# A change to a kernel

A Trainium2 kernel in raw Bass. Each change is traced through the code before it is run; then its result is given, and at the end why.

## The inputs

From the reference program:

~~~python
D_MODEL = 1024
BATCH = 1
SEQ = 256
DEPTH = 2
N_HEADS_MLA = 8
MLA_QK_NOPE = 64
MLA_QK_ROPE = 32
MLA_V = 64
MLA_Q_RANK = 768
MLA_KV_RANK = 256
MLA_QK = MLA_QK_NOPE + MLA_QK_ROPE
N_HEADS_SB = 8
SB_HEAD = 64
N_HEADS_MOBA = 8
MOBA_HEAD = 64
MOBA_BLOCK = 256
MOBA_TOPK = 3
MOBA_Q_CHUNK = 32
Q_BLOCK = 128
ROPE_THETA = 500000.0
PARTIAL_ROPE_DIM = MOBA_HEAD // 4
D_FF = 4 * D_MODEL
N_BRANCH = 3
EPS = 1e-6
NEG_INF = -1e30
W_MLA = N_HEADS_MLA * MLA_V
W_SB = N_HEADS_SB * SB_HEAD
W_MOBA = N_HEADS_MOBA * MOBA_HEAD
IN_SPLITS = (MLA_Q_RANK, MLA_KV_RANK, MLA_QK_ROPE, 3 * W_SB, 3 * W_MOBA, N_BRANCH * D_MODEL)
D_IN = sum(IN_SPLITS)
SPLIT_POINTS = [int(v) for v in np.cumsum(IN_SPLITS)[:-1]]
GRID_W = 64
CTX_LEN = 256
D_MIX = D_MODEL
W_F = D_MIX // 4
W_ATT = D_MIX // 4
W_CONV = D_MIX // 4
W_POOL = D_MIX // 4
HEAD_DIM = 64
N_HEADS = W_ATT // HEAD_DIM
N_KV_HEADS = N_HEADS // 2
GQA = N_HEADS // N_KV_HEADS
KV_DIM = N_KV_HEADS * HEAD_DIM
F_HEADS = 4
def setup_inputs(seed=0):
    out = dict(first_inputs(seed))
    for name, value in second_inputs(seed + 1).items():
        if name != "x":
            out[name + "_2"] = value
    return out
def setup_inputs(seed=0):
    import zlib
    import numpy as np
    out = dict(_drawn_inputs(seed))
    spreads = {}
    factors = {'norm1_g': 4.847,
     'q_norm_g': 8.0,
     'kv_norm_g': 8.0,
     'final_norm_g': 2.745,
     'ctx_2': 6.793,
     'b_mod_2': 2.819,
     'q_gain_2': 28.794,
     'k_gain_2': 29.594,
     'conv_b_2': 43.37,
     'pool_scale_2': 4.818}
    for name, (base, spread) in spreads.items():
        noise = np.random.default_rng([zlib.crc32(name.encode()), seed]).standard_normal(out[name].shape)
        drawn = base * np.exp(spread * noise) if base else spread * noise
        out[name] = __import__('jax').numpy.asarray(drawn.astype(out[name].dtype))
    for name, factor in factors.items():
        out[name] = (out[name] * factor).astype(out[name].dtype)
    return out
~~~

## The kernel

This version passes the check below. Parts that the changes do not touch are left out, as marked.

~~~python
from contextlib import ExitStack
import numpy as np
import concourse.bass as bass
from concourse import mybir
F32 = mybir.dt.float32
F32R = mybir.dt.float32r
BF16 = mybir.dt.bfloat16
I32 = mybir.dt.int32
ACT = mybir.ActivationFunctionType
ALU = mybir.AluOpType
AX_X = mybir.AxisListType.X
LN_EXP = "natural_log_exp_and_others"
P = 128
D = 1024
# ... lines 15 to 17 left out
DEPTH = 2
# ... lines 19 to 23 left out
CW = 256
RAW = 5
CHUNK_RING = 3
SPLIT = 2
SLOT = KT * CW
# ... lines 29 to 34 left out
MLA_SCALE = 1.0 / float(np.sqrt(QK))
HEAD_SCALE = 1.0 / 8.0
SBQ, SBK, SBV, QL, CKV, KPE = 0, 2, 4, 6, 9, 10
MBQ, MBK, MBV, UQ, UKV = 11, 13, 15, 17, 21
GB, WSB, GC, WMB, GA, WMLA, WOUT, FF = 22, 26, 28, 32, 34, 38, 40, 44
FF_ORDER = [("up", 0), ("up", 1), ("down", 0), ("up", 2), ("down", 1), ("up", 3), ("down", 2), ("down", 3)]
FF_STEPS = [(kind, q, c) for kind, q in FF_ORDER for c in range(4)]
N_CHUNKS = FF + len(FF_STEPS)
PAIR_STEP = [6, 8, 10, 12, 17, 19, 21, 23, 25, 27, 29, 31]
PAIR_LAG = 2
SB, MB, MLA = range(3)
N_NEXT = 8
# ... lines 47 to 49 left out
ADA_STEPS = (0, 1, 2, 3, 4, 6, 8, 9, 17, 18, 19, 20, 22, 23, 25, 26)
NEXT_STEPS = (29, 30, 31, 32, 33, 35, 36, 38)
MOD_STEPS = (0, 2, 4, 6, 9, 11, 13, 15, 18, 20, 22, 24)
UNIT_STEP = {("ada", n): j for n, j in enumerate(ADA_STEPS)}
UNIT_STEP.update({("next", n): j for n, j in enumerate(NEXT_STEPS)})
UNIT_STEP.update({("mod2", n): FF + j for n, j in enumerate(MOD_STEPS)})
UNITS = sorted(UNIT_STEP, key=UNIT_STEP.get)
def group_of(unit):
    kind, n = unit
    return ("mod2", n // 4) if kind == "mod2" else ("ada", 1 + n // 8) if kind == "ada" else ("next", 0)
GROUPS = list(dict.fromkeys(group_of(u) for u in UNITS))
# ... lines 61 to 67 stand in the diff
R_NEXT = R_MOD2 + N_MOD2
N_ROWS = R_NEXT + 2 * N_NEXT
GROUP_COLS = 16
def is_down(j):
    return j >= FF and FF_STEPS[j - FF][0] == "down"
def is_out(j):
    return WSB <= j < GC or WMB <= j < GA or WMLA <= j < WOUT
def units_of(j):
# ... lines 76 to 79 left out
    return 2 if is_out(j) else 1
RING = [sum(units_of(i) for i in range(j)) for j in range(N_CHUNKS + 1)]
DONE = [sum(max(1, units_of(i)) for i in range(j)) for j in range(N_CHUNKS + 1)]
# ... lines 83 to 85 left out
K_IDENT, K_ONES, K_TRI, K_BLK, K_PAST, K_NEG = (i * P for i in range(6))
# ... lines 87 to 118 left out
class Links:
    def __init__(self, engine, sem):
        self.engine, self.sem, self.n = engine, sem, 0
    def __call__(self, instruction):
        self.n += 1
        instruction.then_inc(self.sem, 1)
        self.engine.wait_ge(self.sem, self.n)
# ... lines 126 to 135 left out
class Memory:
# ... lines 137 to 142 left out
    def sem(self, name):
        s = self.stack.enter_context(self.nc.semaphore(f"{self.tag}_{name}"))
        self.sems.append(s)
# ... lines 146 to 156 left out
def start_program(nc, a, keep):
    with ExitStack() as stack:
# ... lines 159 to 161 left out
        ada = m.sb("ada", [P, N_NEXT, SLOT])
# ... lines 163 to 186 left out
        with nc.Block() as block:
            @block.sync
            def _(sp):
                sp.dma_start(k[:], a["consts1"]).then_inc(const_in, 16)
                sp.dma_start(x_tok[:], a["x"].rearrange("b (t p) d -> p (b t) d", p=P)).then_inc(x_in, 16)
                for v, src in enumerate((a["c"][0], a["c_2"][0], a["c_ctx_2"])):
                    sp.dma_start(c_rows[v * KT:(v + 1) * KT, :], src.rearrange("(k p) -> k p", p=P)).then_inc(c_in, 16)
                sp.dma_start(c_rows[3 * KT:3 * KT + 2 * N_NEXT, :],
                             a["b_ada"][0, 0:N_NEXT * CW].rearrange("(k p) -> k p", p=P)).then_inc(c_in, 16)
                sp.dma_start(pos_i[:], a["positions"]).then_inc(pos_in, 16)
                for g in range(N_NEXT):
                    sp.dma_start(ada[:, g], a["w_ada"][0, g * P:(g + 1) * P, 0:SLOT]).then_inc(ada_in[g], 16)
# ... lines 199 to 224 left out
            def _(act):
# ... lines 226 to 229 left out
                act.activation(c_exp[:], c_ps[:, 0:3 * KT], ACT.Exp, scale=-1.0).then_inc(c_expd, 1)
# ... lines 231 to 236 left out
                act.activation(half[:], ang[:], ACT.Sin, scale=0.5).then_inc(sin_ready, 1)
# ... lines 238 to 278 left out
def first_layers(nc, a, keep):
    with ExitStack() as stack:
        m = Memory(nc, stack, "first")
        raw = [m.sb(f"raw{i}", [P, SLOT]) for i in range(RAW)]
# ... lines 283 to 310 left out
        gate = m.sb("gate", [P, KT, S])
# ... lines 312 to 338 left out
        raw_in = [m.sem(f"raw_in{i}") for i in range(RAW + 1)]
        evacuated = [m.sem(f"evacuated{i}") for i in range(2)]
        hi_made, lo_made, half_used, unit_done = (m.sem(n) for n in ("hi_made", "lo_made", "half_used", "unit_done"))
        cols_turned, cols_ready, unit_summed, rows_copied, columns_done, group_kept, mod_read, mod2_kept = (
            m.sem(n) for n in ("cols_turned", "cols_ready", "unit_summed", "rows_copied", "columns_done", "group_kept",
# ... lines 344 to 349 left out
        scores_done, second_done, values_done = (m.sem(n) for n in ("scores_done", "second_done", "values_done"))
# ... lines 351 to 354 left out
        gate_ready, merge_added, merged_hi, merged_ready = (
            m.sem(n) for n in ("gate_ready", "merge_added", "merged_hi", "merged_ready"))
        ff_hi_made, ff_ready = m.sem("ff_hi_made"), m.sem("ff_ready")
        act_link, dve_link = m.sem("act_link"), m.sem("dve_link")
        k = keep.consts
        ident, ones = k[:, K_IDENT:K_IDENT + P], k[:, K_ONES:K_ONES + P]
        tri, past = k[:, K_TRI:K_TRI + P], k[:, K_PAST:K_PAST + P]
        eps_col = k[:, K_COL + COL_EPS:K_COL + COL_EPS + 1]
        one_col = k[:, K_ONES:K_ONES + 1]
# ... lines 364 to 378 stand in the diff
                around_moba = UNIT_STEP[kind, i] < MBQ or UNIT_STEP[kind, i] >= FF
                buffer = CHUNK_RING + UNITS.index((kind, i)) % (3 if around_moba else 2)
            place[kind, i] = buffer, len(came[buffer])
            before[kind, i] = came[buffer][-1] if came[buffer] else None
            came[buffer].append((kind, i))
        def shape_of(j):
            if j == KPE:
                return KT, QK
            if UQ <= j < UKV:
                return Q_RANK // P, 2 * QK
            if j == UKV:
                return KV_RANK // P, 1024
            if is_out(j):
                return 4, 512
            return KT, CW
        def source_of(j):
            if j < QL:
                return "w_in", 0, C_SB + j * CW
            if j < KPE:
                return "w_in", 0, C_QL + (j - QL) * CW
            if j == KPE:
                return "w_in", 0, C_KPE - HD
            if j < UQ:
                return "w_in", 0, C_MB + (j - MBQ) * CW
            if j < UKV:
                return "w_uq", 0, (j - UQ) * 2 * QK
            if j == UKV:
                return "w_ukv", 0, 0
            for name, first, gates in (("w_o_sb", WSB, 1), ("w_o_moba", WMB, 2), ("w_o_mla", WMLA, 0)):
                if first - 4 <= j < first:
                    return "w_in", 0, C_GATE + gates * D + (j - first + 4) * CW
                if first <= j < first + 2:
                    return name, 0, (j - first) * 512
            if j < FF:
                return "w_out", 0, (j - WOUT) * CW
            kind, q, c = FF_STEPS[j - FF]
            return ("w_ff1", 0, q * D + c * CW) if kind == "up" else ("w_ff2", q * D, c * CW)
        def view(t, j):
            nk, nc_ = shape_of(j)
            return t[:, 0:nk * nc_].rearrange("p (k c) -> p k c", k=nk)
        def half_columns(j, half):
            nk, nc_ = shape_of(j)
            n = nk // 2 * nc_
            return slice(half * n, half * n + n)
        def split_ahead(split, j, half):
            if j + SPLIT < N_CHUNKS:
# ... lines 425 to 427 left out
                if half or early:
                    split(j + SPLIT, half)
        def landed(engine, item):
            buffer, n = place[item]
            engine.wait_ge(raw_in[buffer], 16 * (n + 1))
        def norms_before(j):
# ... lines 434 to 439 stand in the diff
            engine.wait_ge(evacuated[u % 2], u // 2 + 1)
        def pair_stage(j):
            return [(n, s) for s in (2, 1, 0) for n, at in enumerate(PAIR_STEP) if at + s * PAIR_LAG == j]
        def qkv(branch):
            return {SB: (sb_q, sb_k, sb_v), MB: (mb_q, mb_k, mb_v), MLA: (mla_q, mla_k, mla_v)}[branch]
        ropes = {KPE: (kpe[64:96, :].rearrange("p (a t) -> p a t", a=1), 64, 96, "mla", SWAP_MLA)}
# ... lines 446 to 452 left out
            t = {("mla", 0): keep.cos_mla, ("mla", 1): keep.sin_mla, ("mb", 0): keep.cos_mb,
                 ("mb", 1): keep.sin_mb}[kind, which]
            return t[lo:hi, :].rearrange("p (a t) -> p a t", a=1).broadcast_to([hi - lo, n, S])
        with nc.Fori(0, DEPTH) as layer:
            with nc.Block() as block:
# ... lines 458 to 489 stand in the diff
                            rows_in, 16)
# ... lines 491 to 498 stand in the diff
                        for t in range(nk):
                            if 2 * t in (0, nk):
                                pe.wait_ge(lo_made, 2 * j + 1 + (t > 0))
                            if first is not None:
                                pe.wait_ge(*first(t))
                            for n, (out, still, moving) in enumerate(outs):
# ... lines 505 to 508 left out
                                last = pe.matmul(out, still[1](t), moving[0](t), start=False,
                                                 stop=stop and t == nk - 1, skip_group_check=True)
                            if frees and 2 * t + 2 == nk:
                                last.then_inc(half_used, 1)
                        return last
                    def row_unit(unit):
                        kind, i = unit
                        members = GROUP_UNITS[group_of(unit)]
                        landed(pe, unit)
                        if unit == members[0]:
                            pe.wait_ge(group_kept, GROUPS.index(group_of(unit)))
                            pe.wait_ge(ssq_used, norms_before(UNIT_STEP[unit]))
                        w = raw[place[unit][0]]
                        if kind == "mod2":
# ... lines 523 to 525 left out
                        row_products(pe, rows_ps[:], keep.c_mod if kind == "mod2" else keep.c_ada, tiles,
                                     unit == members[0], unit == members[-1]).then_inc(unit_summed, 1)
                    def group_columns(n):
                        kind, i = GROUPS[n]
                        pe.wait_ge(rows_copied, n + 1)
                        sel = K_SEL + 4 if kind == "mod2" else K_SEL
# ... lines 532 to 540 left out
                    def latent_squares(norm):
                        lo, hi = (0, 6) if norm == NORM_Q else (6, 8)
                        for t in range(lo, hi, 2):
                            wait_evacuated(pe, RING[QL + t // 2])
# ... lines 545 to 549 left out
                    def scores(n):
                        branch, pair = n // 4, n % 4
                        q, kk, _ = qkv(branch)
                        if pair == 0:
                            for j in {SB: range(QL), MB: range(MBV, UQ), MLA: ()}[branch]:
                                wait_evacuated(pe, RING[j])
                            if branch == MB:
                                pe.wait_ge(rope_done, rope_no[MBV - 1] + 1)
                            if branch == MLA:
                                for e in range(6):
                                    wait_evacuated(pe, RING[UKV] + e)
# ... lines 561 to 600 left out
                    def values(n):
# ... lines 602 to 613 left out
                        last.then_inc(values_done, 1)
# ... lines 615 to 620 left out
                    def two(bank):
# ... lines 622 to 626 left out
                    def chunk(j):
# ... lines 628 to 638 left out
                        elif UQ <= j < UKV:
                            pe.wait_ge(lat_ready, 6)
                            by_features(j, two(bank_of(u))[0:QK], w, (lat_hi, lat_lo), 6, QK).then_inc(unit_done, 1)
# ... lines 642 to 664 left out
                        else:
# ... lines 666 to 670 left out
                            by_features(j, two(bank_of(u)), w, h, KT, first=first).then_inc(unit_done, 1)
# ... lines 672 to 690 left out
                def _(act):
                    link = Links(act, act_link)
                    def split(j, half):
# ... lines 694 to 700 left out
                        act.activation(w_hi[j % SPLIT][:, c], raw[j % CHUNK_RING][:, c], ACT.Copy).then_inc(
                            hi_made, 1)
                    def squares(norm):
                        for t in range(0, KT, 2):
                            if norm == NORM2:
                                wait_evacuated(act, RING[WOUT + t // 2])
                            act.activation(sq[:, t:t + 2, :], keep.x[:, t:t + 2, :], ACT.Square).then_inc(sq_ready, 1)
                    def rstd_start(norm, dim):
                        act.wait_ge(ssq_done, norm + 1)
                        link(act.activation(rstd[:], ssq, ACT.Ln, bias=eps_col, scale=1.0 / dim))
                        act.activation(rstd[:], rstd[:], ACT.Exp, scale=-0.5).then_inc(rstd_guess, 1)
                    def h_high(n):
                        for t in range(KT):
                            act.wait_ge(full_ready, 8 * n + t + 1)
                            shift = mod[:, 24 * n + t:24 * n + t + 1]
                            act.activation(h_hi[:, t, :], full[:, t, :], ACT.Identity, bias=shift).then_inc(
                                h_hi_made, 1)
                    def latent_high(norm):
                        lo, hi = (0, 6) if norm == NORM_Q else (6, 8)
                        act.wait_ge(lat_scaled, norm - NORM_Q + 1)
                        for t in range(lo, hi):
                            act.activation(lat_hi[:, t, :], lat[:, t, :], ACT.Copy,
                                           scale=cols[:, R_QN + t:R_QN + t + 1]).then_inc(lat_hi_made, 1)
                    def after_scores(n):
                        if n // 4 == SB:
# ... lines 726 to 731 left out
                            for i in range(2):
                                act.activation(z_soft[i], z_soft[i], ACT.Ln, bias=one_col).then_inc(z_ready, 1)
# ... lines 734 to 740 left out
                    def after_second(n):
                        for i in range(2):
                            if n // 4 == SB:
                                act.wait_ge(arg_ready, 2 * n + i + 1)
                                act.activation(prob_t[i][:], prob_t[i][:], ACT.Exp).then_inc(arg_exp, 1)
# ... lines 746 to 748 left out
                    def after_values(n):
                        act.wait_ge(values_done, n + 1)
                        act.activation(o_hi[n // 4][:, n % 4, :], o_bank[:, 0:S], ACT.Copy).then_inc(o_hi_made, 1)
                    def evacuate(j):
                        if is_out(j) or WOUT <= j < FF or is_down(j):
                            return
                        for e in range(units_of(j)):
                            u = RING[j] + e
                            act.wait_ge(unit_done, DONE[j] + e + 1)
                            done, bank = evacuated[u % 2], dense[u % 2]
                            two = bank[:].rearrange("p (m t) -> p m t", m=2)
                            if j < SBV:
                                dst = (sb_q if j < SBK else sb_k)[:, 2 * (j % 2):2 * (j % 2) + 2, :]
                                act.activation(dst, two, ACT.Copy,
                                               scale=HEAD_SCALE if j < SBK else 1.0).then_inc(done, 1)
                            elif j in (SBV, SBV + 1, MBV, MBV + 1):
                                v, c = (sb_v, j - SBV) if j < QL else (mb_v, j - MBV)
                                act.activation(v[:, :, c * CW:(c + 1) * CW], two, ACT.Copy).then_inc(done, 1)
                            elif j == KPE:
                                act.activation(kpe[64:96, :], bank[64:96, 0:S], ACT.Copy).then_inc(done, 1)
                            elif j < KPE:
                                t = 2 * (j - QL)
                                act.activation(lat[:, t:t + 2, :], two, ACT.Copy)
                                act.activation(sq[:, t:t + 2, :], two, ACT.Square).then_inc(done, 1)
                            elif j < MBV:
                                act.activation(ropes[j][0], two, ACT.Copy,
                                               scale=HEAD_SCALE if j < MBK else 1.0).then_inc(done, 1)
                            elif j < UKV:
                                act.activation(mla_q[0:QK, 2 * (j - UQ):2 * (j - UQ) + 2, :], two[0:QK], ACT.Copy,
                                               scale=MLA_SCALE).then_inc(done, 1)
                            elif j == UKV and e < 4:
                                act.activation(mla_k[0:HD, 2 * e:2 * e + 2, :], two[0:HD], ACT.Copy).then_inc(done, 1)
                            elif j == UKV:
                                act.activation(mla_v[:, e - 4, :], bank[:], ACT.Copy).then_inc(done, 1)
                            elif j < WOUT:
# ... lines 784 to 790 stand in the diff
                                wait_evacuated(act, u)
                                if n >= 2:
                                    act.wait_ge(ff_ready, n - 1)
                                act.activation(relu_sq[n % 2], relu[n % 2], ACT.Square)
                                if c == 0 and q >= 2:
                                    act.wait_ge(unit_done, DONE[DOWN_END[q - 2]])
                                act.activation(ff_hi[q % 2][:, 2 * c:2 * c + 2, :], relu[n % 2],
                                               ACT.Square).then_inc(ff_hi_made, 1)
                    def copy_rows(n):
                        act.wait_ge(unit_summed, UNITS.index(GROUP_UNITS[GROUPS[n]][-1]) + 1)
# ... lines 801 to 806 left out
                    rstd_start(NORM1, D)
# ... lines 808 to 813 left out
                    for j in range(N_CHUNKS):
                        if j == FF:
                            squares(NORM2)
                            rstd_start(NORM2, D)
# ... lines 818 to 829 left out
                                latent_high(NORM_Q + i)
                        if WMLA <= j < WOUT:
                            for e in range(2):
                                t = 4 * (j - WMLA) + 2 * e
                                act.wait_ge(merge_added, 4 + 2 * (j - WMLA) + e + 1)
                                act.activation(h_hi[:, t:t + 2, :], merged[:, t:t + 2, :], ACT.Copy).then_inc(
# ... lines 836 to 842 stand in the diff
                            pool.wait_ge(rope_swapped, rope_no[j] + 1)
                            pool.tensor_tensor(t, t, table(kind, 0, lo, hi, n), ALU.mult).then_inc(rope_cos, 1)
                            pool.wait_ge(rope_cos, rope_no[j] + 1)
                        if j == SPREAD_STEP:
                            pool.wait_ge(values_done, 4)
                            pool.wait_ge(rope_done, rope_no[KPE] + 1)
# ... lines 849 to 851 left out
                        if WMB <= j < GA or WMLA <= j < WOUT:
                            for e in range(2):
                                t = 4 * (j % 2) + 2 * e
                                wait_evacuated(pool, RING[j] + e)
                                pool.tensor_tensor(merged[:, t:t + 2, :], merged[:, t:t + 2, :], gated[:, t:t + 2, :],
                                                   ALU.add).then_inc(merge_added, 1)
                @block.vector
                def _(dve):
                    link = Links(dve, dve_link)
                    def split(j, half):
                        dve.wait_ge(hi_made, 2 * j + half + 1)
                        c = half_columns(j, half)
                        dve.tensor_tensor(w_lo[j % SPLIT][:, c], raw[j % CHUNK_RING][:, c],
                                          w_hi[j % SPLIT][:, c].bitcast(F32), ALU.subtract).then_inc(lo_made, 1)
                    def keep_group(n):
                        kind, g = GROUPS[n]
                        dve.wait_ge(columns_done, n + 1)
                        if kind == "mod2":
                            dve.wait_ge(mod2_kept, 1)
                            picked = group_ps.rearrange("p (b h v) -> p h b v", b=4, h=2)
                            kept = keep.mod2[:, DEPTH - 1, 8 * g:8 * g + 8, :].rearrange("p (h b) v -> p h b v", h=2)
                            bias = cols[:, R_MOD2 + 8 * g:R_MOD2 + 8 * g + 8].rearrange("p (h b) -> p h b", h=2)
                            for v in range(2):
                                last = dve.tensor_tensor(kept[:, :, :, v], picked[:, :, :, v], bias, ALU.add)
                        else:
                            at, out = (R_NEXT, keep.mod_next[:]) if kind == "next" else (
# ... lines 878 to 881 left out
                    def rstd_end(norm, dim):
                        dve.wait_ge(rstd_guess, norm + 1)
                        dve.tensor_scalar(var[:], ssq, 1.0 / dim, EPS, ALU.mult, ALU.add).then_inc(ssq_used, 1)
# ... lines 885 to 892 left out
                    def norm_x(n, norm):
# ... lines 894 to 902 left out
                        else:
                            dve.wait_ge(group_kept, GROUPS.index(("ada", 2)) + 1)
# ... lines 905 to 934 left out
                    def rope(j):
                        t, lo, hi, kind, swap = ropes[j]
                        n, no = t.shape[1], rope_no[j]
                        wait_evacuated(dve, RING[j])
# ... lines 939 to 943 left out
                        dve.tensor_tensor(t, t, other, ALU.add).then_inc(rope_done, 1)
                        dve.wait_ge(rope_done, no + 1)
                    def after_scores(n):
                        if n // 4 == SB:
                            for i in range(2):
                                dve.wait_ge(z_ready, 2 * n + i + 1)
                                link(dve.scalar_tensor_tensor(out=prob[i][:], in0=s_bank[i][:, 0:384], scalar=0.0,
                                                              in1=z_soft[i], op0=ALU.max, op1=ALU.add))
# ... lines 952 to 959 left out
                        for i in range(2):
                            dve.wait_ge(exp_ready, 2 * (n - 4) + i + 1)
                            link(dve.reciprocal(rsum[:, i, :], psums[:, i, :]))
# ... lines 963 to 975 left out
                                              ALU.mult).then_inc(prob_t_ready, 1)
                    def after_values(n):
                        dve.wait_ge(o_hi_made, n + 1)
                        o = o_hi[n // 4][:, n % 4, :]
                        dve.tensor_tensor(o_lo[n // 4][:, n % 4, :], o_bank[:, 0:S], o.bitcast(F32),
                                          ALU.subtract).then_inc(o_ready, 1)
# ... lines 982 to 993 stand in the diff
                            for e in range(2):
                                t, u = 4 * (j % 2) + 2 * e, RING[j] + e
                                dve.wait_ge(unit_done, DONE[j] + e + 1)
                                if first == 2:
                                    dve.wait_ge(merge_added, t // 2 + 1)
                                dst = gated if first else merged
                                dve.tensor_tensor(dst[:, t:t + 2, :], gate[:, t:t + 2, :],
                                                  dense[u % 2][:].rearrange("p (m t) -> p m t", m=2),
                                                  ALU.mult).then_inc(evacuated[u % 2], 1)
                        elif WOUT <= j < FF:
                            u = RING[j]
                            dve.wait_ge(unit_done, DONE[j] + 1)
                            residual(2 * (j - WOUT), dense[u % 2], 16).then_inc(evacuated[u % 2], 1)
                        elif j in UP_NO:
# ... lines 1008 to 1012 left out
                        elif is_down(j) and FF_STEPS[j - FF][1] == 3:
# ... lines 1014 to 1016 left out
                    def residual(t, bank, gate_at):
                        for c in range(2):
                            last = dve.scalar_tensor_tensor(
                                out=keep.x[:, t + c, :], in0=bank[:, c * S:(c + 1) * S],
                                scalar=mod[:, gate_at + t + c:gate_at + t + c + 1], in1=keep.x[:, t + c, :],
                                op0=ALU.mult, op1=ALU.add)
                        return last
                    dve.tensor_copy(keep.mod2[:, 0], keep.mod2[:, 1]).then_inc(mod2_kept, 1)
# ... lines 1025 to 1028 left out
                    for j in range(N_CHUNKS):
# ... lines 1030 to 1035 left out
                        if j == WOUT:
                            dve.wait_ge(group_kept, GROUPS.index(("ada", 1)) + 1)
# ... lines 1038 to 1043 left out
                        if WMLA <= j < WOUT:
                            for e in range(2):
                                t = 4 * (j - WMLA) + 2 * e
                                dve.wait_ge(merged_hi, 2 * (j - WMLA) + e + 1)
# ... lines 1048 to 1067 left out
    at = np.where((i[:, None] % HD) < 32, n[None, :] // GRID_W, n[None, :] % GRID_W).astype(np.float32)
# ... lines 1069 to 1088 left out
def second_start(nc, a, keep, keep2):
    with ExitStack() as stack:
# ... lines 1091 to 1104 left out
        with nc.Block() as block:
            @block.sync
            def _(sp):
                sp.dma_start(ctx_tok[:], a["ctx_2"].rearrange("b (t p) d -> p (b t) d", p=P)).then_inc(ctx_in, 16)
# ... lines 1109 to 1119 left out
                sp.dma_start(rows[n_rows - KT:n_rows, :], a["final_norm_g"].rearrange("(k p) -> k p", p=P)).then_inc(
                    rows_in, 16)
                sp.dma_start(keep2.consts[:], a["consts2"]).then_inc(const_in, 16)
                sp.wait_ge(const_in, 16)
            @block.tensor
            def _(pe):
# ... lines 1126 to 1137 left out
                pe.wait_ge(rows_in, 16 * (8 * DEPTH + 1))
                pe.transpose(cols_ps[:, 0:n_rows], rows[:], k[0:n_rows, K_IDENT:K_IDENT + n_rows]).then_inc(cols_turned, 1)
            @block.scalar
            def _(act):
# ... lines 1142 to 1147 left out
                act.activation(rstd[:], rstd[:], ACT.Exp, scale=-0.5).then_inc(rstd_guess, 1)
# ... lines 1149 to 1168 left out
    link(dve.scalar_tensor_tensor(out=var, in0=var, scalar=-0.5, in1=rstd, op0=ALU.mult, op1=ALU.mult))
    link(dve.tensor_tensor(var, var, rstd, ALU.mult))
    link(dve.scalar_tensor_tensor(out=rstd, in0=var, scalar=1.5, in1=rstd, op0=ALU.add, op1=ALU.mult))
def second_layer(nc, a, keep, keep2, l):
# ... lines 1173 to 1175 left out
    with ExitStack() as stack:
        m = Memory(nc, stack, f"second{l}")
        raw = [m.sb(f"raw{i}", [P, KT, W2]) for i in range(RAW2)]
# ... lines 1179 to 1215 left out
        raw_in = [m.sem(f"raw_in{i}") for i in range(RAW2)]
# ... lines 1217 to 1219 left out
        lo_made = [m.sem(f"lo_made{i}") for i in range(2)]
# ... lines 1221 to 1224 left out
        scores_done, second_done, values_done, max_ready, exp_ready, prob_ready, prob_t_ready, o_read = (
            m.sem(n) for n in ("scores_done", "second_done", "values_done", "max_ready", "exp_ready", "prob_ready",
# ... lines 1227 to 1234 left out
        one_col = k[:, K_ONES:K_ONES + 1]
# ... lines 1236 to 1252 left out
        def landed(engine, c):
            engine.wait_ge(raw_in[c % RAW2], 16 * (c // RAW2 + 1))
        def low_by_pool(c):
            return ctx_out or c % 2 == 1
        def wait_low(engine, c):
            engine.wait_ge(lo_made[c % 2], c // 2 + 1)
        def wait_evacuated(engine, n):
            engine.wait_ge(evacuated[n % 2], n // 2 + 1)
# ... lines 1261 to 1263 left out
        for n, (kind, j) in enumerate(steps):
# ... lines 1265 to 1285 left out
        with nc.Block() as block:
            @block.sync
            def _(sp):
                for c, i in enumerate(chunks):
                    if c >= RAW2:
                        wait_low(sp, c - RAW2)
                    if i < N_IN2:
                        src = a["w_in_2"][l, :, i * W2:(i + 1) * W2]
                    else:
                        src = a["w_out_2"][l, :, (i - N_IN2) * W2:(i - N_IN2 + 1) * W2]
                    sp.dma_start(raw[c % RAW2][:], src.rearrange("(k p) c -> p k c", p=P)).then_inc(
                        raw_in[c % RAW2], 16)
                    if c == RAW2:
                        sp.dma_start(wf[:], a["w_fourier_2"][l].rearrange("(k p) c -> p k c", p=P)).then_inc(
                            small_in, 16)
                        sp.wait_ge(blank, 1)
# ... lines 1302 to 1306 left out
            def _(pe):
# ... lines 1308 to 1342 left out
                def values(n):
# ... lines 1344 to 1346 left out
                    nk = 4 - 2 * s
# ... lines 1348 to 1353 left out
                    last.then_inc(values_done, 1)
                def unit(n):
# ... lines 1356 to 1433 left out
            def _(act):
                link = Links(act, act_link)
                def split(c):
# ... lines 1437 to 1439 left out
                    act.activation(w_hi[c % SPLIT][:], raw[c % RAW2][:], ACT.Copy).then_inc(hi_made, 1)
                def rstd_start(norm, dim, w):
# ... lines 1442 to 1444 left out
                    act.activation(r_, r_, ACT.Exp, scale=-0.5).then_inc(rstd_guess, 1)
# ... lines 1446 to 1461 left out
                def evacuate(n):
                    kind, j = steps[n]
                    bank, done = dense[n % 2], evacuated[n % 2]
# ... lines 1465 to 1469 left out
                    if name in ("q", "k"):
                        w = width(j)
                        act.activation(qk[:, j, 0:w], bank[:, 0:w], ACT.Copy, scale=HEAD_SCALE if name == "q" else 1.0)
                        act.activation(qk_sq[:, j, 0:w], bank[:, 0:w], ACT.Square).then_inc(done, 1)
                    elif name == "v":
                        act.activation(v[:], bank[:].rearrange("p (t c) -> p t c", t=4), ACT.Copy).then_inc(done, 1)
                    elif name in silu:
# ... lines 1477 to 1479 left out
                        act.activation(z, z, ACT.Ln, bias=one_col).then_inc(silu_soft, 1)
                    elif name == "up":
                        act.activation(up[:, 0:T // P, (j - 18) * P:(j - 17) * P],
                                       bank[:, 0:T].rearrange("p (t c) -> p t c", c=P), ACT.Copy).then_inc(done, 1)
                    elif name in ("uf", "cb", "cc"):
                        dst = {"uf": uf, "cb": cb, "cc": cc}[name]
                        act.activation(dst[:, j % 2, 0:T], bank[:, 0:T], ACT.Copy).then_inc(done, 1)
                    elif name == "pool_mean":
                        act.activation(dt[:, j, 0:T], bank[:, 0:T], ACT.Copy).then_inc(done, 1)
# ... lines 1489 to 1491 left out
                    elif name == "fourier_seq":
                        act.activation(yf[:, j, 0:T], bank[:, 0:T], ACT.Copy).then_inc(done, 1)
# ... lines 1494 to 1506 left out
                for n in range(2 * KT):
# ... lines 1508 to 1510 left out
                    if s == 0:
                        act.activation(h_hi[:, t, c], full[:, t, c], ACT.Identity, bias=mod[:, t, 0:1]).then_inc(
# ... lines 1513 to 1564 left out
            def _(dve):
# ... lines 1566 to 1644 left out
                def evacuate(n):
                    kind, j = steps[n]
                    bank, done = dense[n % 2], evacuated[n % 2]
# ... lines 1648 to 1726 left out
        self.mod2 = m.sb("mod2", [P, DEPTH, N_MOD2, 2])
# ... lines 1728 to 1793 left out
~~~

## The check

Each version is built for the chip and then run in the instruction-level simulator with its race detector on. The run must end, and the outputs must be finite and agree with the reference within bounds. A version can fail by a data race, a semaphore race, a deadlock, NaN or inf, wrong values, a read of memory that it has not written, or a refusal by the build. The simulator fills memory that was never written with NaN and refuses most reads of bytes that still belong to an earlier tile. The race detector takes semaphore waits and drains, with what follows from them, as order. Queue order serves between TensorE's matmuls and transposes, except in the row-tile case below; on another engine it does not order a compute instruction's write after an earlier compute instruction's read, whatever the distance. It also counts as data races, when nothing orders them, two engines on one PSUM bank and 32-partition quadrant, reads included; two matmuls from different row tiles of one tiling mode into one bank and quadrant; and two Pool instructions in which different Q7 cores both read or both write the same 16 partitions, the cores being counted from each operand's start partition. A wait on an engine's compute instruction covers its earlier compute instructions. Most reads of SBUF or PSUM bytes last written under another tensor's name are refused, padding included.

## Change 1, to the kernel above

~~~diff
--- before.py
+++ after.py
@@ -61,7 +61,6 @@
 GROUP_UNITS = {g: [u for u in UNITS if group_of(u) == g] for g in GROUPS}
 GROUP_END = {g: UNIT_STEP[GROUP_UNITS[g][-1]] for g in GROUPS}
 SELECT_LAG = 1
-SUM_AHEAD = 4
 LAT_STEP = (12, 15)
 SPREAD_STEP = 16
 R_ADA, R_N1, R_N2, R_QN, R_KVN, R_MOD2 = 0, 48, 56, 64, 70, 72
@@ -364,15 +363,8 @@
         def diagonal(t):
             return t.rearrange("p (b t) -> p b t", b=3)[:, 0:3:2, :]
         past2 = past.rearrange("p (a t) -> p a t", a=1).broadcast_to([P, 2, P])
-        stream = []
-        for j in range(N_CHUNKS + SUM_AHEAD):
-            if j < SUM_AHEAD:
-                stream.append(("chunk", j))
-            stream += [unit for unit in UNITS if UNIT_STEP[unit] == j - SUM_AHEAD]
-            if SUM_AHEAD <= j < N_CHUNKS:
-                stream.append(("chunk", j))
         place, before, came = {}, {}, [[] for _ in raw]
-        for kind, i in stream:
+        for kind, i in [("chunk", j) for j in range(N_CHUNKS)] + UNITS:
             if kind == "chunk":
                 buffer = i % CHUNK_RING
             else:
@@ -434,6 +426,27 @@
             return 1 + sum(j > at for at in LAT_STEP) + (j >= FF)
         def groups_before(j):
             return sum(GROUP_END[g] + SELECT_LAG < j for g in GROUPS)
+        def units_to_load(j):
+            if j < 0:
+                return [u for u in UNITS if before[u] is None and place[u][0] < RAW + 1 and u[0] == "ada"]
+            return [u for u in UNITS if before[u] is not None and j == max(
+                UNIT_STEP[before[u]], WMLA if place[u][0] == RAW and u[0] == "mod2" else 0)]
+        def load_unit(engine, unit, one):
+            kind, i = unit
+            buffer = place[unit][0]
+            if before[unit] is not None:
+                engine.wait_ge(unit_summed, UNITS.index(before[unit]) + 1)
+            if kind == "mod2":
+                if buffer == RAW:
+                    engine.wait_ge(values_done, 4 * MB + 4)
+                src = a["w_mod_2"][one, i % 4 * 2 * P:(i % 4 + 1) * 2 * P, i // 4 * D:(i // 4 + 1) * D]
+                dst = raw[buffer][:].rearrange("p (k c) -> p k c", k=2)
+            else:
+                group = group_of(unit)[1]
+                src = a["w_ada"][bass.ds(DEPTH - 1, 1) if kind == "next" else one,
+                                 i % 8 * P:(i % 8 + 1) * P, group * SLOT:(group + 1) * SLOT]
+                dst = raw[buffer][:].rearrange("p (k c) -> p k c", k=1)
+            engine.dma_start(dst, src.rearrange("a (k p) c -> p (a k) c", p=P)).then_inc(raw_in[buffer], 16)
         def groups_at(j, lag):
             return [n for n, g in enumerate(GROUPS) if GROUP_END[g] + lag == j]
         def wait_evacuated(engine, u):
@@ -458,32 +471,16 @@
                 @block.sync
                 def _(sp):
                     one = bass.ds(layer, 1)
-                    def load(kind, i):
-                        buffer, n = place[kind, i]
+                    def load(i):
+                        buffer, n = place["chunk", i]
                         if n:
-                            old, o = before[kind, i]
-                            if old == "chunk":
-                                sp.wait_ge(lo_made, 2 * o + 2)
-                            else:
-                                sp.wait_ge(unit_summed, UNITS.index((old, o)) + 1)
-                        if buffer == RAW and kind == "mod2":
-                            sp.wait_ge(values_done, 4 * MB + 4)
-                        if kind == "mod2":
-                            src = a["w_mod_2"][one, i % 4 * 2 * P:(i % 4 + 1) * 2 * P, i // 4 * D:(i // 4 + 1) * D]
-                            dst = raw[buffer][:].rearrange("p (k c) -> p k c", k=2)
-                        elif kind != "chunk":
-                            group = group_of((kind, i))[1]
-                            src = a["w_ada"][bass.ds(DEPTH - 1, 1) if kind == "next" else one,
-                                             i % 8 * P:(i % 8 + 1) * P, group * SLOT:(group + 1) * SLOT]
-                            dst = raw[buffer][:].rearrange("p (k c) -> p k c", k=1)
-                        else:
-                            name, r0, c0 = source_of(i)
-                            nk, ncol = shape_of(i)
-                            src = a[name][one, r0:r0 + nk * P, c0:c0 + ncol]
-                            dst = view(raw[buffer], i)
-                        sp.dma_start(dst, src.rearrange("a (k p) c -> p (a k) c", p=P)).then_inc(
+                            sp.wait_ge(lo_made, 2 * before["chunk", i][1] + 2)
+                        name, r0, c0 = source_of(i)
+                        nk, ncol = shape_of(i)
+                        src = a[name][one, r0:r0 + nk * P, c0:c0 + ncol]
+                        sp.dma_start(view(raw[buffer], i), src.rearrange("a (k p) c -> p (a k) c", p=P)).then_inc(
                             raw_in[buffer], 16)
-                    load(*stream[0])
+                    load(0)
                     for name, at, n in (("b_ada", R_ADA, 48), ("norm1_g", R_N1, 8), ("norm2_g", R_N2, 8),
                                         ("q_norm_g", R_QN, 6), ("kv_norm_g", R_KVN, 2), ("b_mod_2", R_MOD2, N_MOD2)):
                         sp.dma_start(rows[at:at + n, :], a[name][one].rearrange("a (k p) -> (a k) p", p=P)).then_inc(
@@ -491,8 +488,8 @@
                     sp.dma_start(rows[R_NEXT:R_NEXT + 2 * N_NEXT, :],
                                  a["b_ada"][DEPTH - 1, 0:N_NEXT * CW].rearrange("(k p) -> k p", p=P)).then_inc(
                                      rows_in, 16)
-                    for item in stream[1:]:
-                        load(*item)
+                    for i in range(1, N_CHUNKS):
+                        load(i)
                 @block.tensor
                 def _(pe):
                     def products(j, outs, nk, first=None, frees=True, start=True, stop=True):
@@ -784,7 +781,11 @@
                                 t = 2 * ((j - GB) % 6)
                                 if t == 0 and j > GB:
                                     wait_evacuated(act, RING[j] - 1)
-                                act.activation(gate[:, t:t + 2, :], two, ACT.Exp, scale=-1.0).then_inc(done, 1)
+                                g = gate[:, t:t + 2, :]
+                                act.activation(g, two, ACT.Exp, scale=-1.0).then_inc(done, 1)
+                                wait_evacuated(act, u)
+                                link(act.activation(g, g, ACT.Ln, bias=one_col))
+                                act.activation(g, g, ACT.Exp, scale=-1.0).then_inc(gate_ready, 1)
                             else:
                                 n, (_, q, c) = UP_NO[j], FF_STEPS[j - FF]
                                 act.activation(relu[n % 2], two, ACT.Relu).then_inc(done, 1)
@@ -836,7 +837,13 @@
                                     merged_hi, 1)
                 @block.gpsimd
                 def _(pool):
+                    one = bass.ds(layer, 1)
+                    landed(pool, ("chunk", 0))
+                    for unit in units_to_load(-1):
+                        load_unit(pool, unit, one)
                     for j in range(N_CHUNKS):
+                        for unit in units_to_load(j):
+                            load_unit(pool, unit, one)
                         if j in ropes:
                             t, lo, hi, kind, _ = ropes[j]
                             n = t.shape[1]
@@ -982,12 +989,6 @@
                     def evacuate(j):
                         if j in ropes:
                             rope(j)
-                        elif GB <= j < WOUT and not is_out(j):
-                            t = 2 * ((j - GB) % 6)
-                            g = gate[:, t:t + 2, :]
-                            wait_evacuated(dve, RING[j])
-                            link(dve.tensor_scalar(g, g, 1.0, None, ALU.add))
-                            dve.reciprocal(g, g).then_inc(gate_ready, 1)
                         elif is_out(j):
                             first = {WSB: 0, WMB: 1, WMLA: 2}[j - j % 2]
                             dve.wait_ge(gate_ready, 4 * first + 4)
~~~

### Trace

1. The hunks in order.
   - `SUM_AHEAD` goes.
   - The `stream` list goes; `place`, `before` and `came` are now built from all chunks, then `UNITS`.
   - `units_to_load` and `load_unit` are new: w_ada and w_mod_2 into `raw[3..5]`, with `raw_in[3..5]`, `unit_summed` and `values_done`.
   - SP's `load` handles chunks only: `raw[0..2]`, `raw_in[0..2]`, `lo_made`.
   - ACT's gate evacuation gains Ln and a second Exp in `gate`, using `evacuated`, `act_link` and `gate_ready`.
   - Pool takes a wait on chunk 0 and issues the unit DMAs.
   - DVE loses its gate branch: add 1, reciprocal, `gate_ready`.

2. Does the new order alter a buffer's history? Chunks use `i % CHUNK_RING`, so buffers 0 to 2; units use 3 and up. The two families never share a list in `came`, and `UNITS` is walked in step order as the old stream did. A chunk's predecessor is therefore a chunk, and `before["chunk", i][1]` is an index. Chunk 3 waits `lo_made >= 2`, chunk 4 waits 4, and the last waits for both halves of the chunk three earlier. These are the old values.

3. Is every unit loaded, once and in order per buffer? `UNITS` indices 0–15 are ada, 16–23 next, 24–35 mod2. Steps below 11 or at least 44 use three buffers, the rest two.
   - Indices 0–7 take 3,4,5,3,4,5,3,4. Indices 0, 1, 2 have no predecessor, are ada, and load at -1.
   - Index 3 loads at step 0, 4 at 1, 5 at 2, 6 at 3, 7 at 4.
   - Index 8 (buffer 3) follows index 6 and loads at 8; index 9 follows 7, at 9; index 10 follows 8, at 17.
   - Index 23 follows 21 (step 35). Index 24 follows 22, at 36; index 25 follows 23, at 38.
   - Index 26 (buffer 5) follows index 5 (step 6); the WMLA term lifts it to 38.
   - Index 29 follows 26, at 48. Index 35 follows 32, at 44+18=62.

   All are below `N_CHUNKS` = 44+32 = 76, and each fits exactly one value of j. Each load precedes its use: index 10 loads at 17 and is used at 19.

4. Can a DMA overwrite a buffer still being read? `engine.wait_ge(unit_summed, UNITS.index(before[unit]) + 1)` follows the last row product of the previous holder, an increment on the matmul itself. Index 26 also waits `values_done` 8, which is pair 7; the old code had the same two conditions for buffer 5. The units with no predecessor start in a fresh block of the layer, as SP's did. The readers use `landed(pe, unit)` at 16*(n+1); each buffer's next DMA is issued only after the earlier one was consumed, so partial counts of two DMAs cannot mix on one semaphore. The Trainium skill's DMA page warns about exactly that mixing; here it is closed by `unit_summed`.

5. Does Pool's `landed(pool, ("chunk", 0))` form a semaphore race? It waits `raw_in[0] >= 16`. The next increments come from chunk 3, issued after `lo_made >= 2`, which follows DVE's split, ACT's split and the landing of chunk 0. The full 16 of chunk 0 is present before any later increment, so only chunk 0 can satisfy it. Semaphores 0–2 are now raised by SP alone, and 3–5 by Pool alone.

6. Can Pool's in-order queue close a cycle? Pool at j blocks until PE has summed the unit of step j.
   - j=0..9: PE needs indices 0–9, which are loaded at or before Pool steps 9; index 7, used at 9, is loaded at 4. No rope work precedes KPE=10.
   - Ropes at 10 to 14 come after the wait on index 7 (step 9). PE's MOBA scores, starting at step 17, need those ropes, and Pool holds no load between 9 and 17.
   - j=16: Pool waits `values_done` 4, pair 3 at 12+4=16. PE's unit at 17 is index 8, already loaded at 8, and 18 is index 9, loaded at 9. Step 19 needs Pool at 17, which needs only PE's unit of 17.
   - j=32, 33: Pool waits for the summed units first, then for DVE's evacuation, then adds. PE's units there were loaded at 30 and 31.
   - j=38: Pool waits for index 23, loaded at 35, and for `values_done` 8, reached near step 27. ACT waits `merge_added` 5 from this same Pool step; PE's row unit at 38 needs only the landed buffer, and chunk 38's weights were split ahead, at step 36. `merged` is needed by PE from WOUT=40.
   - j=44 and up: Pool has nothing but loads. Index 24 is ready from step 36.

   The exact place of `row_unit` inside PE's step is left out, but either side of `chunk(j)` leaves this chain acyclic.

7. Are the Pool DMAs legal? They are plain copies to SBUF of 128 partitions, without a transpose; ada rows are 2048 elements, mod2 two runs of 1024. The same operands passed on SP, where a cast could not run, so dtypes match. `one` comes from the loop variable inside `Fori`, now used on Pool; its register on that engine is not shown. The DMA page allows plain copies from GpSimd.

8. Is the gate arithmetic right? `Exp(-z)` gives e; Ln with scale 1 and `one_col` gives ln(1+e); Exp with scale -1 gives 1/(1+e), the sigmoid the DVE produced. In plain arithmetic an overflow to +inf would yield exp(-inf)=0, and the reciprocal gave 0 too. The ScalarE page names one table set with exp and ln, so no wrong table is forced; its Exp error of 165 ULP is near 2e-5 relative, and the old gate already held one Exp. `one_col` is [P,1] of ones, used by `z_soft` already.

9. Are the three ACT passes ordered? The first Exp increments `evacuated[u % 2]` and `wait_evacuated(act, u)` waits for u//2+1, which cannot be reached without it, since unit u-2 in that bank was counted before. Ln is followed by `link`, the second Exp by `gate_ready`. In-place read after write is therefore waited for at each pass. PE may rewrite the bank after the first Exp, and the later passes touch only `gate`.

10. Does DVE still see finished gates, and are they safe from overwriting? `dve.wait_ge(gate_ready, 4 * first + 4)` expects four increments per branch: 22–25, 28–31, 34–37, one each from ACT. For j=28 and 34, t is 0 and `wait_evacuated(act, RING[j] - 1)` waits for DVE's last multiply of the previous branch, which covers the earlier ones. At j=29 the same ACT queue has passed that wait.

11. What went with the DVE branch? Its wait on `evacuated` for gate chunks ordered DVE after ACT at those steps. DVE still waits `hi_made` for each half two chunks ahead, so it keeps following ACT. Gate steps now match no DVE branch: `is_out` is false, they lie below WOUT, and are neither up nor down. Fewer links only shorten a local count.

12. Weighing: no fault found. The riskiest new access is Pool's write of index 26 into buffer 5 at step 38; the waits on `unit_summed` 6 and `values_done` 8 close it. What remains is the unseen position of `row_unit` and any left-out use of `stream`. The forecast is that the version passes.

Verdict before the run: it passes the check (chance of passing: 83 in 100).

### Result

The version failed with a semaphore race.

~~~text
SemaphoreRace: Pool (I-7254) drains, which waits for semaphore $131 first_raw_in3 to reach 480, the software DGE's count for the DMAs it queued on it, but the semaphore is at 240 after being decremented or cleared without a dma_reset: on hardware Pool is still waiting (dma_reset the semaphore before clearing it).
~~~

## Trying a fix

Pool's drain expects `first_raw_in3` to reach 480, its software DGE's own count of the DMAs queued there, while the semaphore holds 240. `load_unit(pool, unit, one)` makes them software DGE. Buffer 3 takes unit indices 0, 3, 6, 8, 10, 12, 14, 16, 18, 20, 22, 24, 27, 30 and 33: fifteen increments of 16, or 240 a layer. Two passes of `Fori` make 480, yet the semaphore is cleared between them, likely in a left-out line, without `dma_reset`. Buffer 4 has the same slip at 240 a layer, buffer 5 at 96. A repair can be a queue without that count, or a reset at the unseen clear. ACT issues hardware DGE and stays separate from SP's chunks. It must load one step later, since at step 44 it feeds the norm which PE's unit awaits.

~~~diff
--- before.py
+++ after.py
@@ -814,4 +814,6 @@
                     h_high(0)
                     for j in range(N_CHUNKS):
+                        for unit in units_to_load(j - 1):
+                            load_unit(act, unit, bass.ds(layer, 1))
                         if j == FF:
                             squares(NORM2)
@@ -838,11 +840,5 @@
                 @block.gpsimd
                 def _(pool):
-                    one = bass.ds(layer, 1)
-                    landed(pool, ("chunk", 0))
-                    for unit in units_to_load(-1):
-                        load_unit(pool, unit, one)
                     for j in range(N_CHUNKS):
-                        for unit in units_to_load(j):
-                            load_unit(pool, unit, one)
                         if j in ropes:
                             t, lo, hi, kind, _ = ropes[j]
~~~

No DMA on `raw_in[3]` to `raw_in[5]` is queued by Pool any more, so no software count outlives the clear. The new risk is a cycle through ACT's queue. At step j it waits only for the unit of step j-1 or earlier; index 10 loads at 18 for use at 19, index 18 at 30 for 31, index 27 at 45 for 50. An unseen ACT step that PE needs earlier could still deadlock, which seems unlikely. Chance of passing: 82 in 100.

The patched version passed the check.

The run confirms that unit loads queued by ACT pass where the same loads queued by Pool failed; the patched version was not run on a chip. The patch cures the fault: no DMA on `raw_in[3]` to `raw_in[5]` is left on the software DGE. It gives up Pool as the issuing queue and puts waits on `unit_summed` into ACT's queue, up to one step later. Resetting the semaphores with `dma_reset` at their clear is the other place, in lines left out. The message reports that the semaphore was decremented or cleared without a `dma_reset`; that this is a clear between the layers is read from the restarting waits and the count of 240, since the line is left out. ACT's freedom from a cycle was inferred before the run. "At step j it waits only for the unit of step j-1 or earlier" leaves out one wait: at step 39 ACT loads index 26 and also waits for `values_done` 8, which is pair 7, due near step 27. The added wait on chunk 0 went too, untested alone. "It must load one step later, since at step 44" holds for a wait at the top of ACT's step; a later place inside the step was not tried.

## Why change 1 failed

The rule that decides the case comes from the message: Pool's drain waits for the software DGE's running count of the DMAs queued on a semaphore, and a clear without a `dma_reset` leaves that count standing.

`landed` waits for `16 * (n + 1)`, with `n` counted within one layer, so the semaphore has to start each layer at zero. Before the change SP issued these loads on the hardware DGE, and no Pool drain had a count of them to wait for.

On a chip, by the message, Pool would still be waiting, a hang (not run there).

The trace in hindsight. Step 5 is where the question was missed, though what it states holds. It recorded "3–5 by Pool alone" and judged the semaphores inside a single layer. It never asked whether a reset between layers serves a Pool DMA as it served an SP DMA.

Step 7 called the Pool DMAs legal from shape and dtype, resting on "The same operands passed on SP". The move changed the descriptor generator from hardware to software, and with it the bookkeeping behind the semaphore.

The printed code showed that a clear was needed: `nc.Fori(0, DEPTH)` stands around the block, and `landed` waits for per-layer values on `raw_in[buffer]`. That no `dma_reset` precedes it shows only in the message.

Step 12 listed as open only the place of `row_unit` and a left-out use of `stream`; the clearing of `raw_in[3..5]` between layers belonged on that list. The load steps of step 3 stand. In step 6 the units that PE needs at steps 0 to 9 are indices 0–7, not 0–9; indices 8 and 9 are used at 17 and 18. The gate rewrite of steps 8 to 10 is kept whole in the patched version, which passed.

To carry over. When Pool queues DMAs on a semaphore that is cleared or decremented, as in a loop whose waits restart at zero each trip, check how that is done: by the message, the software DGE's count survives a clear or decrement made without `dma_reset`. In a loop, compare the total over all trips with the value left in the last trip.
